# A change to a kernel

A Trainium2 kernel in raw Bass. Each change is traced through the code before it is run; then its result is given, and at the end why.

## The inputs

From the reference program:

~~~python
D_MODEL = 1024
BATCH = 1
SEQ = 512
DEPTH = 2
DEC_BATCH = 8
DEC_SEQ = 4
PAST_LEN = 2048
PAGE_SIZE = 128
H_A = 4
DK_A = 64
DV_A = 128
GATE_RANK = 16
GATE_TAU = 16.0
CHUNK = 64
H_B = 8
P_B = 64
N_B = 64
G_B = 2
CONV_W = 4
D_B = H_B * P_B
CONV_DIM = D_B + 2 * G_B * N_B
POOL_WINDOWS = (2, 4, 8, 16)
POOL_GROUP = 128
D_C = len(POOL_WINDOWS) * POOL_GROUP
POOL_BUF = max(POOL_WINDOWS) - 1
H_D = 8
HD_D = 64
D_D = H_D * HD_D
MOBA_BLOCK = 256
MOBA_TOPK = 3
MOBA_QBLOCK = 32
ROT_DIM = HD_D // 4
ROPE_THETA = 500000.0
N_GROUPS = 4
EXP_PER_GROUP = 8
TOP_FINE = 2
D_EXPERT = 256
D_AB_OUT = H_A * DV_A + D_B
D_CD_OUT = D_C + D_D
DN_ALPHA = (2 * DEPTH) ** 0.25
DN_BETA = (8 * DEPTH) ** -0.25
LN_EPS = 1e-5
RMS_EPS = 1e-6
kernel_name = 'hybrid_gla_ssd_pool_moba_hmoe_step'
~~~

The reference program's inputs, by name, type and shape:

~~~text
x_prompt: float32 [1, 512, 1024]
x_sample: float32 [8, 4, 1024]
state_gla: float32 [8, 4, 64, 128]
state_ssm: float32 [8, 8, 64, 64]
state_conv: float32 [8, 3, 768]
state_pool: float32 [8, 15, 512]
cache_k: float32 [160, 128, 8, 64]
cache_v: float32 [160, 128, 8, 64]
page_table: int32 [8, 16]
ab_w_in: float32 [1024, 2840]
ab_w_gate2: float32 [16, 256]
ab_b_gate: float32 [256]
ab_gla_norm: float32 [128]
ab_conv_w: float32 [4, 768]
ab_conv_b: float32 [768]
ab_dt_bias: float32 [8]
ab_a_log: float32 [8]
ab_d_skip: float32 [8]
ab_ssm_norm: float32 [512]
ab_w_out: float32 [1024, 1024]
cd_w_in: float32 [1024, 2048]
cd_w_pool: float32 [4, 128, 128]
cd_pool_scale: float32 [512]
cd_w_out: float32 [1024, 1024]
moe_w_coarse: float32 [2, 1024, 4]
moe_b_coarse: float32 [2, 4]
moe_w_fine: float32 [2, 4, 1024, 8]
moe_b_fine: float32 [2, 4, 8]
moe_w_gate_up: float32 [2, 4, 8, 1024, 512]
moe_w_down: float32 [2, 4, 8, 256, 1024]
ln_g: float32 [2, 2, 1024]
ln_b: float32 [2, 2, 1024]
~~~

## The kernel

This version passes the check below. Parts that the changes do not touch are left out, as marked.

~~~python
from contextlib import ExitStack
import numpy as np
import concourse.bass as bass
from concourse import mybir
F32 = mybir.dt.float32
I32 = mybir.dt.int32
ALU = mybir.AluOpType
ACT = mybir.ActivationFunctionType
AX = mybir.AxisListType
D = 1024
KD = D // 128
SEQ, NB, NS = 512, 8, 4
NTOK = SEQ + NB * NS
TILES = [(t, 128) for t in range(4)] + [(4, NB * NS)]
ORDER = TILES[4:] + TILES[:4]
ALPHA = 4 ** 0.25
LN_EPS, RMS_EPS = 1e-5, 1e-6
PAST, PAGE, NPG = 2048, 128, 16
# ... lines 19 to 21 left out
NE, SLOT, DE = 32, 64, 256
NPAIR = (NE + (2 * NTOK - NE) // SLOT + 1) // 2
NTILE = 2 * NPAIR
ROWS = 640
FAR = 8192.0
# ... lines 27 to 54 left out
    dest = np.concatenate([tok, tok + ROWS], axis=1)
    parts["dest"] = np.where(np.tile(tok < NTOK, 2), dest - FAR, 0)
# ... lines 57 to 64 left out
    half = 8
# ... lines 66 to 70 left out
    at, cols, out = 0, {}, []
# ... lines 72 to 76 left out
    return np.ascontiguousarray(np.concatenate(out, axis=1)), cols
class Count:
    def __init__(self, eng, sem):
        self.eng, self.sem, self.n = eng, sem, 0
    def add(self, ins):
        ins.then_inc(self.sem, 1)
        self.n += 1
    def wait(self):
        self.eng.wait_ge(self.sem, self.n)
    def step(self, ins):
        self.add(ins)
        self.wait()
class Scope(ExitStack):
# ... lines 90 to 93 left out
    def sb(self, name, shape, dt=F32):
        return self.enter_context(self.nc.sbuf_tensor(f"{self.name}_{name}", shape, dt))
    def ps(self, name, cols=512):
        return self.enter_context(self.nc.psum_tensor(f"{self.name}_psum_{name}", [128, cols], F32))
    def sem(self, name):
        if f"{self.name}_{name}" in self.kept:
            return self.kept[f"{self.name}_{name}"]
        sem = self.enter_context(self.nc.semaphore(f"{self.name}_{name}"))
        self.used.append(sem.num)
        return sem
    def block(self):
        return self.enter_context(self.nc.Block())
def tok0(t):
    return 128 * t
# ... lines 108 to 125 left out
def combine_stage(nc, name, C, X, lng, lnb, y_dram, E, xT=None, rows=None, out=None):
    with Scope(nc, name) as s:
        gb = s.sb("gb", [128, 2, D])
        st, mv = s.sb("st", [128, 5, 2, 6]), s.sb("mv", [128, 5, 2])
        rstd, nmr = s.sb("rstd", [128, 5]), s.sb("nmr", [128, 5])
        y = [w[:, 0:2 * D].rearrange("p (k n) -> p k n", k=2) for w in E.wg[0:5]]
        if xT is not None:
            pt = [s.ps(f"t{i}") for i in range(2)]
        (paired, gb_in, added, dv, var_in, root, mean_in, normed, final, T_in, T_out) = (s.sem(x) for x in (
            "paired", "gb_in", "added", "dve_steps", "var_in", "root", "mean_in", "normed", "final", "T_in", "T_out"))
        y_in = [s.sem(f"y_in{i}") for i in range(5)]
        stored = s.sem("stored") if out else s.sem("rows_stored")
# ... lines 138 to 171 left out
        def _(dve):
            c, V = Count(dve, dv), nc.vector
            def add(i, t, P):
                x = X[:P, t, :]
                dve.wait_ge(paired, i + 1)
                V.scalar_tensor_tensor(out=x, in0=x, scalar=ALPHA, in1=y[t][:P, 0, :], op0=ALU.mult, op1=ALU.add)\
                 .then_inc(added, 1)
                dve.wait_ge(added, i + 1)
                for h in range(2):
                    c.add(V.bn_stats(st[:P, t, h, :], x[:, h * 512:(h + 1) * 512]))
                c.wait()
                c.step(V.bn_aggr(mv[:P, t, :], st[:P, t, :, :].rearrange("p a b -> p (a b)")))
                V.tensor_scalar(rstd[:P, t:t + 1], mv[:P, t, 1:2], LN_EPS, None, ALU.add).then_inc(var_in, 1)
# ... lines 185 to 189 left out
            def affine(i, t, P):
                dve.wait_ge(normed, i + 1)
                if i == 0:
                    dve.wait_ge(gb_in, 32)
                c.step(V.tensor_tensor(X[:P, t, :], X[:P, t, :], gb[:P, 0, :], ALU.mult))
                V.tensor_tensor(X[:P, t, :], X[:P, t, :], gb[:P, 1, :], ALU.add).then_inc(final, 1)
# ... lines 196 to 237 left out
def mixer_ab(nc, A, C, consts, X, xT, pages, kpages, row):
    HALF = NTOK // 2
    with Scope(nc, "ab") as s:
        w = [s.sb(f"w{i}", [128, KD, 512]) for i in range(3)]
        I = MixerInputs(A, s)
# ... lines 243 to 263 left out
        part = [spare[:, 4096 + 512 * i:4608 + 512 * i] for i in range(2)]
# ... lines 265 to 286 left out
        late, stored = s.kept["late_loaded"], s.kept["ab_stored"]
# ... lines 288 to 348 left out
        def _(pe):
# ... lines 350 to 377 left out
            def logits():
# ... lines 379 to 399 left out
            def base(i):
# ... lines 401 to 419 left out
                sums = (lam[:, t, :, :] if t < 4 else lams[:, :, :]).rearrange("p c h -> p (c h)")
                mm(pb[:, 16:16 + n], C("ones")[:P, :], sums, start=True, stop=True)
                for f in range(2):
                    nc.tensor.transpose(pb[:P, 80 + f * 128:80 + (f + 1) * 128], kT[:, f, tk], C("ident"))
                nc.tensor.transpose(pb[:P, 336:464], BT[:, tk], C("ident"))
# ... lines 425 to 430 left out
                    last = nc.tensor.transpose(px[:P, f * 128:(f + 1) * 128], xbcC[:, f, tk], C("ident"))
                last.then_inc(based, 1)
            def rows(i):
# ... lines 434 to 469 left out
            def outputs(i):
# ... lines 471 to 496 left out
                for c in range(2):
                    o, at, tc = slice(64 * c, 64 * c + 64), (2 * t + c) % 3, slice(64 * c, 64 * c + 64)
# ... lines 499 to 528 left out
            def flip(i):
                t, P, tk = tile(i)
                pe.wait_ge(final, i + 1)
                for h in range(2):
                    out = begin(f"f{t}{h}")
                    for c in range(4):
                        last = nc.tensor.transpose(out[:, c * P:(c + 1) * P],
                                                   yo[i % 2][:P, (4 * h + c) * 128:(4 * h + c + 1) * 128], C("ident")[:P, :P])
                    last.then_inc(summed, 1)
# ... lines 538 to 699 left out
        def _(dve):
# ... lines 701 to 728 left out
            def decay(i):
# ... lines 730 to 735 left out
                c.wait()
# ... lines 737 to 784 left out
            def leave(i):
                t, P, tk = tile(i)
                y, o = yo[i % 2][:P, 512:1024], yo[i % 2][:P, 0:512]
                dve.wait_ge(outs, i + 1)
                if t < 4:
                    c.step(V.tensor_tensor(y.rearrange("p (h d) -> p h d", h=8), pr0[:P, :].rearrange("p (h d) -> p h d", h=8),
                                           ecum[i % 2][:P, 0:8].unsqueeze(2).to_broadcast([P, 8, 64]), ALU.mult))
                else:
                    for q in range(4):
                        c.add(V.tensor_tensor(y[:, 128 * q:128 * q + 128].rearrange("p (h d) -> p h d", h=2),
                                              pr0[32 * q:32 * q + 32, 0:128].rearrange("p (h d) -> p h d", h=2),
                                              ecum[i % 2][:P, 2 * q:2 * q + 2].unsqueeze(2).to_broadcast([P, 2, 64]), ALU.mult))
                    c.wait()
                V.tensor_tensor(y, y, pc[:P, :], ALU.add).then_inc(y_out, 1)
                if t < 4:
                    copied(dve, f"r{t}")
                    dve.wait_ge(o_sq, i + 1)
                    V.tensor_tensor(o, px[:P, :], r2[t % 2][:P, :], ALU.mult).then_inc(o_out, 1)
                else:
                    c.step(V.tensor_copy(o, px[:P, :]))
                    for h in range(4):
                        oh = o[:, 128 * h:128 * h + 128]
                        last = V.tensor_tensor(oh, oh, pr1[32 * h:32 * h + 32, 0:128], ALU.add)
                    last.then_inc(o_out, 1)
            def gate(i):
# ... lines 810 to 815 left out
            def settle(i):
# ... lines 817 to 830 left out
                V.scalar_tensor_tensor(out=y, in0=y, scalar=ms[:P, t, 4:5], in1=I.norms[:P, 128:640],
                                       op0=ALU.mult, op1=ALU.mult).then_inc(final, 1)
            def turned(i):
                t, P, tk = tile(i)
                ready(dve, f"f{t}1")
                V.tensor_copy(xT[:, 4:8, tk], bank(f"f{t}1")[:, :4 * P].rearrange("p (c n) -> p c n", c=4)).then_inc(by_dve, 1)
# ... lines 837 to 839 left out
            c.wait()
# ... lines 841 to 869 left out
            c.wait()
# ... lines 871 to 886 left out
            c.wait()
# ... lines 888 to 923 left out
            c.wait()
# ... lines 925 to 953 left out
def rank(V, c, dst, val, gt, eq, lt):
    lead, n = list(val.shape[:-1]), val.shape[-1]
    full = lead + [n, n]
# ... lines 957 to 963 left out
class Experts:
    RING = 3
    def __init__(self, nc, A, M, l):
        self.tokof = M.sb("tokof", [128, NPAIR], I32)
        self.dest = M.sb("dest", [128, NPAIR], I32)
        self.share = M.sb("share", [128, NPAIR])
# ... lines 970 to 975 left out
        self.up_in = [[M.sem(f"up{h}_in{i}") for i in range(self.RING)] for h in range(2)]
        self.down_in = [M.sem(f"down_in{i}") for i in range(self.RING)]
# ... lines 978 to 980 left out
    def load_up(self, eng, i):
        for h in range(2):
            part = slice(2048 * h, 2048 * h + 2048)
# ... lines 984 to 998 left out
        for i in pairs:
            self.load_up(eng, i)
            self.load_down(eng, i)
    def rows(self, pool, xd, i, landed):
# ... lines 1003 to 1015 stand in the diff
        mx4, mx8, v2 = s.sb("mx4", [128, 1]), s.sb("mx8", [128, 1]), s.sb("v2", [128, 1])
        sel, sel4, pick = s.sb("sel", [128, 8]), s.sb("sel4", [128, 8, 4]), s.sb("pick", [128, 8])
# ... lines 1018 to 1024 stand in the diff
        away, ex, rr = s.sb("away", [128, 32]), s.sb("ex", [128, NTILE - NE]), s.sb("rr", [128, 2, 10])
        to = s.sb("to", [128, 2, NPAIR])
# ... lines 1027 to 1049 stand in the diff
                  .then_inc(w_in[h], 16)
            for t in range(4):
# ... lines 1052 to 1059 stand in the diff
                    sp.wait_ge(summed, 10)
                    E.load_up(sp, E.RING - 1)
                sp.wait_ge(final, i + 1)
                sp.dma_start(rows[tok0(t):tok0(t) + P, :], X[:P, t, :]).then_inc(stored, 16)
            E.load_down(sp, E.RING - 1)
            sp.wait_ge(stored, 16 * 5)
        @block.gpsimd
        def _(pool):
            for x in E.xg:
                nc.gpsimd.memset(x[:, :], 0.0).then_inc(blank, 1)
            pool.wait_ge(blank, 2)
            pool.wait_ge(told, 1)
            pool.wait_ge(stored, 16 * 5)
# ... lines 1073 to 1075 left out
        def _(pe):
            def project(i, h, ks):
                t, P = ORDER[i]
                if ks[0] == 0:
                    if i == 0:
                        pe.wait_ge(w_in[h], 16)
                    if 2 * i + h >= 3:
                        pe.wait_ge(added, 2 * i + h - 2)
                if t == 4:
                    last = sum_in_quarters(nc, pp[h], 512, lambda k: mixT[:, k, 512:544], lambda k: w[h][:, k, :])
                else:
                    for k in ks:
                        last = nc.tensor.matmul(pp[(2 * i + h) % 3][:P, :], mixT[:, k, tok0(t):tok0(t) + P],
# ... lines 1089 to 1121 stand in the diff
                                            skip_group_check=True)
# ... lines 1123 to 1176 stand in the diff
                dve.wait_ge(root, i + 1)
# ... lines 1178 to 1183 stand in the diff
                    x = X[:P, t, 512 * h:512 * h + 512]
                    dve.wait_ge(normed, 2 * i + h + 1)
                    c.step(V.tensor_tensor(x, x, gb[:P, 0, 512 * h:512 * h + 512], ALU.mult))
                    last = V.tensor_tensor(x, x, gb[:P, 1, 512 * h:512 * h + 512], ALU.add)
                last.then_inc(final, 1)
# ... lines 1189 to 1198 stand in the diff
                c.step(V.tensor_scalar(r4[:P, :], r4[:P, :], 0.0, None, ALU.is_equal))
                c.step(V.tensor_tensor(sel4[:P, :, :], lf, r4[:P, :].unsqueeze(1).to_broadcast([P, 8, 4]), ALU.mult))
                c.step(V.tensor_reduce(sel[:P, :], sel4[:P, :, :], AX.X, ALU.add))
                rank(V, c, r8[:P, :], sel[:P, :], gt8[:P, :, :], eq8[:P, :, :], lt8[:P, :, :])
                for k in range(2):
                    c.add(V.tensor_scalar(oh[:P, k, :], r8[:P, :], float(k), None, ALU.is_equal))
                c.wait()
                for k in range(2):
                    c.add(V.tensor_tensor(As[:P, k, t, :].rearrange("p (g e) -> p g e", g=4),
                                          r4[:P, :].unsqueeze(2).to_broadcast([P, 4, 8]),
# ... lines 1209 to 1222 stand in the diff
            def position(i):
                t, P = ORDER[i]
# ... lines 1225 to 1246 stand in the diff
            position(4)
            dve.wait_ge(positioned, 5)
            r10, b10 = rsel[:, :, :].rearrange("p k t -> p (k t)"), bsel[:, :, :].rearrange("p k t -> p (k t)")
            c.add(V.tensor_scalar(hi[:, :], r10, SLOT - 0.5, None, ALU.is_gt))
            c.step(V.tensor_tensor(base[:, :], r10, b10, ALU.add))
            c.step(V.tensor_tensor(pos[:, :], hi[:, :], b10, ALU.mult))
            c.step(V.tensor_tensor(base[:, :], base[:, :], pos[:, :], ALU.subtract))
            dve.wait_ge(placed, 1)
# ... lines 1255 to 1259 left out
            c.step(V.tensor_tensor(pos[:, :], asel[:, :], base[:, :], ALU.add))
            c.step(V.tensor_tensor(ge[:, :, :], pos[:, :].unsqueeze(2).to_broadcast([128, 10, NPAIR + 1]),
                                   C("m128").unsqueeze(1).to_broadcast([128, 10, NPAIR + 1]), ALU.is_ge))
            c.add(V.tensor_reduce(rr[:, 0, :], ge[:, :, 1:NPAIR + 1], AX.X, ALU.add))
# ... lines 1264 to 1269 stand in the diff
            c.step(V.tensor_tensor(ssum[:, :], ssum[:, :], pgrp[:, :], ALU.mult))
# ... lines 1271 to 1311 stand in the diff
                for h in range(2):
# ... lines 1313 to 1319 stand in the diff
    NR = E.RING
    main = NE // 2
    parts = ((main, main + 1), (main + 1, NPAIR))
    with Scope(nc, name) as s:
        wg, wd = E.wg, E.wd
# ... lines 1325 to 1327 left out
        Y = [s.sb(f"Y{i}", [128, D]) for i in range(2)]
# ... lines 1329 to 1331 left out
        py = [s.ps(f"y{i}") for i in range(2)]
        wx = [s.sem(f"extra_weights{i}") for i in range(NR)]
        xl = [s.sem(f"rows{i}") for i in range(2)]
        ys = [s.sem(f"kept{i}") for i in range(2)]
        (xt, xta, xtd, gu, sl, hr, ht, htc, dn, ya, ydv) = (s.sem(x) for x in (
# ... lines 1337 to 1341 left out
        def _(pool):
            def rows(i):
                pool.wait_ge(xt, i - 1)
                E.rows(pool, xd, i, xl[i % 2])
            def weights(i):
                pool.wait_ge(gu, i - NR + 1)
                pool.wait_ge(dn, i - NR + 1)
                for a in range(2):
                    at = 2 * (i - main) + a
# ... lines 1351 to 1354 left out
            def scatter(i):
                pool.wait_ge(ya, i + 1)
                pool.wait_ge(ydv, i + 1)
                nc.gpsimd.indirect_dma_start(out=yd, in_=Y[i % 2][:, :], in_offset=None,
                                             out_offset=bass.IndirectOffsetOnAxis(ap=E.dest[:, i:i + 1], axis=0),
                                             bounds_check=2 * ROWS - 1, oob_is_err=False).then_inc(ys[i % 2], 16)
# ... lines 1361 to 1394 left out
        def _(pe):
# ... lines 1396 to 1402 left out
                    last = nc.tensor.transpose(px[j // 4][:, (j % 4) * 128:(j % 4) * 128 + 128], xv[:, j, :], C("ident"))
                last.then_inc(xt, 1)
            def gate_up(i, h):
                if i < main:
                    pe.wait_ge(E.up_in[h][i % NR], 32 * (i // NR + 1))
# ... lines 1408 to 1427 left out
                    last = nc.tensor.transpose(ph[:, j * 128:(j + 1) * 128], hv[:, j, :], C("ident"))
                last.then_inc(ht, 1)
            def down(i):
                if i < main:
                    pe.wait_ge(E.down_in[i % NR], 32 * (i // NR + 1))
# ... lines 1433 to 1461 left out
        def copy_x(i, half, eng, sem):
# ... lines 1463 to 1467 left out
            ins.then_inc(sem, 1)
        def copy_y(i, half, eng, sem):
# ... lines 1470 to 1472 left out
            dst, share = Y[i % 2][:, 512 * half:512 * half + 512], E.share[:, i:i + 1]
            ins = nc.scalar.activation(dst, py[half][:, :], ACT.Copy, scale=share) if half == 0 else \
                nc.vector.tensor_scalar(dst, py[half][:, :], share, None, ALU.mult)
            ins.then_inc(sem, 1)
# ... lines 1477 to 1520 left out
class PageLoads:
# ... lines 1522 to 1527 left out
    def k_plain(self, sp, n):
        G, pq, slot = n // 4, n % 4, n % 2
        for b in range(2):
            for j in range(4):
                at = (4 * G + b) * NPG + 4 * pq + j
# ... lines 1533 to 1536 left out
    def k_gather(self, pool, n):
        G, pq, slot = n // 4, n % 4, n % 2
        for b in range(2, 4):
            for j in range(4):
                at = (4 * G + b) * NPG + 4 * pq + j
# ... lines 1542 to 1545 left out
    def v_gather(self, pool, n):
        G, pq, slot = n // 4, n % 4, n % 2
        for b in range(4):
            at = (4 * G + b) * 4 + pq
# ... lines 1550 to 1552 left out
def mixer_cd(nc, A, C, X, xT, pages, kpages, table):
    mixT = xT
    scale = 64 ** -0.5
    flat = X[:, :, :].rearrange("p t n -> p (t n)")
    S = [flat[:, 2048 * G:2048 * G + 2048] for G in range(2)]
    Q = flat[:, 4096:5120].rearrange("p (b c n) -> p b c n", b=NB, c=4)
    with Scope(nc, "cd") as s:
# ... lines 1560 to 1571 left out
        own, ownT = s.sb("own", [128, 32]), s.sb("ownT", [32, 2, 128])
# ... lines 1573 to 1581 left out
        part = s.sb("part", [128, 512])
        P = [s.sb(f"P{i}", [128, 2, 512]) for i in range(2)] + [S[1][:, 0:1024].rearrange("p (h n) -> p h n", h=2)]
# ... lines 1584 to 1589 left out
        w_in = [s.sem(f"w_in{i}") for i in range(2)]
# ... lines 1591 to 1654 left out
        def _(pe):
# ... lines 1656 to 1659 left out
            def project(x, t):
                j, r = job_of[x, t], "qkv".index(x) % 2
                if t == "part":
                    pe.wait_ge(w_in[r], 16 if x in "qk" else 32)
                out = bank(j)
                if t == "part":
                    for k2 in range(2):
                        for q in range(4):
                            last = nc.tensor.matmul(out[32 * q:32 * q + 32, :], xT[:, 2 * q + k2, 512:544],
                                                    w[r][:, 2 * q + k2, :], start=(k2 == 0), stop=(k2 == 1),
                                                    tile_position=(0, 32 * q))
                elif t == 4:
                    pe.wait_ge(evicted, job_of[x, "part"] + 1)
                    last = nc.tensor.matmul(out[0:32, :], C("sum4"), part[:, :], start=True, stop=True)
                else:
                    for k in range(KD):
                        last = nc.tensor.matmul(out[:, :], xT[:, k, tok0(t):tok0(t) + 128], w[r][:, k, :],
                                                start=(k == 0), stop=(k == KD - 1))
                last.then_inc(jobs, 1)
# ... lines 1679 to 1693 left out
            def turn(x, t):
                i, n = turn_of[x, t], rows_of[t]
                pe.wait_ge(rotated, i + 1)
                if i:
                    pe.wait_ge(turned_c, i)
                for f in range(4):
                    last = nc.tensor.transpose(bc[:, f * n:(f + 1) * n], qk[:n, t, f * 128:(f + 1) * 128],
                                               C("ident")[:n, :n])
                last.then_inc(turned, 1)
            def score(n):
                G, slot = n // 4, n % 2
                if n == 0:
                    pe.wait_ge(q_built, 1)
                pe.wait_ge(k_in[slot], 128 * (n // 2 + 1))
                pe.wait_ge(g_in[slot], 128 * (n // 2 + 1))
                if n:
                    pe.wait_ge(scored_c, score_count(n) - 1)
                for c in range(4):
                    for b in range(4):
                        KT = kv[slot][:, b, :].rearrange("p (j c x) -> p j c x", j=4, c=4)
                        last = nc.tensor.matmul(bd[32 * b:32 * b + 32, :], Q[:, 4 * G + b, c, :], KT[:, :, c, :],
                                                start=(c == 0), stop=(c == 3), tile_position=(0, 32 * b))
                last.then_inc(scored, 1)
# ... lines 1717 to 1736 left out
                        last = nc.tensor.transpose(probs_at(G, q)[:, r * 128:(r + 1) * 128], Pv[:, r, :], C("ident"))
# ... lines 1738 to 1741 left out
                nc.tensor.transpose((bh, bd)[G][0:32, 0:128], own[:, :], C("ident")).then_inc(own_T, 1)
# ... lines 1743 to 1902 left out
        def _(act):
# ... lines 1904 to 1920 left out
            def copy_turned(x, t):
                i, n = turn_of[x, t], rows_of[t]
                act.wait_ge(turned, i + 1)
                half = 0 if x == "q" else 4
# ... lines 1925 to 2047 left out
        def _(dve):
            c, V = Count(dve, dv), nc.vector
            lt8 = C("lt8").rearrange("p (n m) -> p n m", n=8)
            def rotate(x, t):
# ... lines 2052 to 2062 left out
                c.wait()
# ... lines 2064 to 2083 left out
            def soften(G):
                c.wait()
# ... lines 2086 to 2104 left out
            def outputs(G):
                dve.wait_ge(summed, G + 1)
# ... lines 2107 to 2114 left out
            def window(g):
# ... lines 2116 to 2135 left out
                c.wait()
# ... lines 2137 to 2153 left out
            def p_place(f):
                dve.wait_ge(p_out, 4 * f + 4)
                dve.wait_ge(jobs, MJ)
                V.tensor_copy(mixT[:, 4 + f, 0:512], bc[:, :]).then_inc(p_outc, 1)
# ... lines 2158 to 2160 left out
            c.wait()
# ... lines 2162 to 2215 left out
IN = ["x_prompt", "x_sample", "state_gla", "state_ssm", "state_conv", "state_pool", "cache_k", "cache_v",
# ... lines 2217 to 2223 left out
def build(nc, A, cols, ncols):
    xd = nc.dram_tensor("token_rows", [NTOK, D], F32).ap()
    xs = nc.dram_tensor("kept_rows", [NTOK, D], F32).ap()
# ... lines 2227 to 2231 left out
    Scope.used, Scope.kept = [], {n: nc.alloc_semaphore(n) for n in names}
    with Scope(nc, "top") as S:
        X = S.sb("X", [128, 5, D])
        consts = S.sb("consts", [128, ncols])
        xT = S.sb("xT", [128, KD, NTOK])
        lg = S.sb("lg", [128, 5, 36])
        def C(name):
            return consts[:, cols[name][0]:cols[name][1]]
# ... lines 2240 to 2243 left out
        def rows_at(l, t):
            if l:
                return xs[tok0(t):tok0(t) + TILES[t][1], :]
            return A["x_prompt"][0, tok0(t):tok0(t) + 128, :] if t < 4 else A["x_sample"].rearrange("b s d -> (b s) d")
        for l in range(2):
            if l == 1:
                reset_stage(nc)
                mixer_cd(nc, A, C, X, xT, pages, kpages, table)
# ... lines 2252 to 2258 stand in the diff
                              xT=None if l else xT, rows=None if l else xs, out=(A["y_p"], A["y_s"]) if l else None)
def kernel(**inputs):
    import concourse.bacc as bacc
    import concourse.bass_utils as bass_utils
    nc = bacc.Bacc("TRN2", target_bir_lowering=False, num_devices=1)
    table, cols = constants()
    arrays = {n: np.ascontiguousarray(inputs[n]) for n in IN}
    arrays["consts"] = table
    rows = np.concatenate([arrays["x_prompt"].reshape(SEQ, D), arrays["x_sample"].reshape(NB * NS, D)])
# ... lines 2268 to 2279 left out
    w_router = np.concatenate([coarse, fine.transpose(0, 2, 1, 3).reshape(2, D, 32)], axis=2)
    arrays["w_router"] = np.ascontiguousarray(w_router.reshape(2, KD, 128, 36).transpose(0, 2, 1, 3))
    arrays["b_router"] = np.concatenate([arrays.pop("moe_b_coarse"), arrays.pop("moe_b_fine").reshape(2, 32)], axis=1)
    arrays["cache_kT"] = np.ascontiguousarray(arrays.pop("cache_k").reshape(-1, PAGE, 4, 128).transpose(0, 3, 2, 1))\
        .reshape(-1, 128, 512)
    arrays["pool_state_T"] = np.ascontiguousarray(
        arrays.pop("state_pool").reshape(NB, PBUF, 4, 128).transpose(3, 2, 0, 1)).reshape(128, 4 * NB * PBUF)
    arrays["pool_scale_T"] = np.ascontiguousarray(arrays.pop("cd_pool_scale").reshape(4, 128).T)
    gla = arrays.pop("state_gla").reshape(NB, 2, 2, 64, 128).transpose(2, 3, 1, 0, 4)
# ... lines 2289 to 2294 stand in the diff
        A[n] = nc.dram_tensor("in_" + n, a.shape, mybir.dt.from_np(a.dtype), kind="ExternalInput").ap()
        feed["in_" + n] = a
    for n, shape in OUT + TURNED:
        A[n] = nc.dram_tensor("out_" + n, shape, F32, kind="ExternalOutput").ap()
# ... lines 2299 to 2310 left out
    return tuple(np.ascontiguousarray(a) for a in got)
~~~

## The check

Each version is built for the chip and then run in the instruction-level simulator with its race detector on. The run must end, and the outputs must be finite and agree with the reference within bounds. A version can fail by a data race, a semaphore race, a deadlock, NaN or inf, wrong values, a read of memory that it has not written, or a refusal by the build. The simulator fills memory that was never written with NaN and refuses most reads of bytes that still belong to an earlier tile.

## Change 1, to the kernel above

~~~diff
--- before.py
+++ after.py
@@ -1003,13 +1003,15 @@
         pool.indirect_dma_start(out=self.xg[i % 2][:, :], out_offset=None, in_=xd,
                                 in_offset=bass.IndirectOffsetOnAxis(ap=self.tokof[:, i:i + 1], axis=0),
                                 bounds_check=NTOK - 1, oob_is_err=False).then_inc(landed, 16)
-def settle_stage(nc, name, C, X, lng, lnb, mixT, w_dram, l, w_router, b_router, lg, xT, rows, E, back):
+def settle_stage(nc, name, C, X, lng, lnb, ln_T, mixT, w_dram, l, w_router, b_router, lg, xT, rows, E, back):
     with Scope(nc, name) as s:
         gb = E.wd[-1][:, 0:2 * D].rearrange("p (a n) -> p a n", a=2)
         w = E.w_out
         st, mv = s.sb("st", [128, 5, 2, 6]), s.sb("mv", [128, 5, 2])
         rstd, nmr = s.sb("rstd", [128, 5]), s.sb("nmr", [128, 5])
         wr, br = s.sb("wr", [128, KD, 36]), s.sb("br", [128, 36])
+        gbT, wrg = s.sb("gbT", [128, 2, KD]), s.sb("wrg", [128, KD, 36])
+        csum, cbias, shift = s.sb("csum", [128, 36]), s.sb("cbias", [128, 36]), s.sb("shift", [128, 36])
         gt4, eq4 = s.sb("gt4", [128, 4, 4]), s.sb("eq4", [128, 4, 4])
         gt8, eq8 = s.sb("gt8", [128, 8, 8]), s.sb("eq8", [128, 8, 8])
         r4, r8 = s.sb("r4", [128, 4]), s.sb("r8", [128, 8])
@@ -1018,7 +1020,7 @@
         oh = s.sb("oh", [128, 2, 8])
         dif, ssum, pgrp = s.sb("dif", [128, 5, 5]), s.sb("ssum", [128, 5]), s.sb("pg", [128, 5])
         As, A12 = s.sb("As", [128, 2, 5, 32]), s.sb("A12", [128, 5, 32])
-        own = s.sb("own", [128, 2, 32])
+        own, own2 = s.sb("own", [128, 2, 32]), s.sb("own2", [128, 2, 32])
         rsel, bsel = s.sb("rsel", [128, 2, 5]), s.sb("bsel", [128, 2, 5])
         hi, base, asel, pos = (s.sb(x, [128, 10]) for x in ("hi", "base", "asel", "pos"))
         cmpT, tilesT = s.sb("cmpT", [32, 8]), s.sb("tilesT", [32, 1])
@@ -1027,23 +1029,29 @@
         gate = s.sb("gate", [128, 2, 5])
         free = xT[:, :, :].rearrange("p k n -> p (k n)")
         ohr = free[:, 0:1280].rearrange("p (a n) -> p a n", a=10)
-        ci = free[:, 1280:1280 + 20 * NPAIR].rearrange("p (a b n) -> p a b n", a=10, b=2)
-        far = free[:, 2048:2368].rearrange("p (a n) -> p a n", a=10)
-        ge = free[:, 2432:2432 + 10 * (NPAIR + 1)].rearrange("p (a n) -> p a n", a=10)
-        big = free[:, 2816:2816 + 32 * (NTILE - NE)].rearrange("p (a n) -> p a n", n=32)
+        ci = free[:, 1280:1280 + 30 * NPAIR].rearrange("p (a b n) -> p a b n", a=10, b=3)
+        at = 1280 + 30 * NPAIR
+        far = free[:, at:at + 320].rearrange("p (a n) -> p a n", a=10)
+        ge = free[:, at + 320:at + 320 + 10 * (NPAIR + 1)].rearrange("p (a n) -> p a n", a=10)
+        at += 320 + 10 * (NPAIR + 1)
+        big = free[:, at:at + 32 * (NTILE - NE)].rearrange("p (a n) -> p a n", n=32)
         pp = [s.ps(f"p{i}") for i in range(3)]
         pt = [s.ps(f"t{i}") for i in range(2)]
         pm, pr = [s.ps(f"m{i}") for i in range(2)], s.ps("r")
         (gb_in, router_in, summed, added, dv, var_in, root, mean_in, normed, final, T_in, T_out, logits, logit_c,
-         assigned, ranked, counted, positioned, placed, tiled, ex_in, ex_out, onehots, toks, told, blank, stored) = (s.sem(x) for x in (
+         assigned, ranked, counted, positioned, placed, tiled, ex_in, ex_out, onehots, destined, shared, toks, told, blank, stored, scaled, prepared, prepared_c) = (s.sem(x) for x in (
              "gb_in", "router_in", "summed", "added", "dve_steps", "var_in", "root", "mean_in", "normed", "final",
              "T_in", "T_out", "logits", "logits_copied", "assigned", "ranked", "counted", "positioned", "placed", "tiled",
-             "exp_in", "exp_out", "onehots", "toks", "told", "blank", "rows_stored"))
+             "exp_in", "exp_out", "onehots", "destined", "shared", "toks", "told", "blank", "rows_stored", "router_scaled",
+             "router_prepared", "prepared_copied"))
         w_in = [s.sem(f"w_in{h}") for h in range(2)]
         x_in = [s.sem(f"x_in{i}") for i in range(5)]
         block = s.block()
         @block.sync
         def _(sp):
+            sp.dma_start(wr[:, :, :], w_router[l]).then_inc(router_in, 16)
+            sp.dma_start(gbT[:, :, :], ln_T).then_inc(router_in, 16)
+            sp.dma_start(br[:, :], b_router[l].partition_broadcast(128)).then_inc(router_in, 16)
             sp.dma_start(X[0:32, 4, :], back(4)).then_inc(x_in[4], 16)
             for h in range(2):
                 sp.dma_start(w[h][:, :, :], w_dram.rearrange("(k p) n -> p k n", p=128)[:, :, 512 * h:512 * h + 512])\
@@ -1052,8 +1060,6 @@
                 sp.dma_start(X[:, t, :], back(t)).then_inc(x_in[t], 16)
             sp.dma_start(gb[:, 0, :], lng.partition_broadcast(128)).then_inc(gb_in, 16)
             sp.dma_start(gb[:, 1, :], lnb.partition_broadcast(128)).then_inc(gb_in, 16)
-            sp.dma_start(wr[:, :, :], w_router[l]).then_inc(router_in, 16)
-            sp.dma_start(br[:, :], b_router[l].partition_broadcast(128)).then_inc(router_in, 16)
             E.fill(sp, range(E.RING - 1))
             for i, (t, P) in enumerate(ORDER):
                 if i == 4:
@@ -1089,33 +1095,41 @@
                                                 w[h][:, k, :], start=(k == 0), stop=(k == KD - 1))
                 if ks[-1] == KD - 1:
                     last.then_inc(summed, 1)
-            def flip(i):
+            def prepare():
+                pe.wait_ge(scaled, 1)
+                for k in range(KD):
+                    nc.tensor.matmul(pm[0][:, 0:36], C("ones"), wrg[:, k, :], start=(k == 0), stop=(k == KD - 1))
+                for k in range(KD):
+                    last = nc.tensor.matmul(pm[0][:, 36:72], gbT[:, 1, k:k + 1].to_broadcast([128, 128]), wr[:, k, :],
+                                            start=(k == 0), stop=(k == KD - 1))
+                last.then_inc(prepared, 1)
+            def flip(i, h):
                 t, P = ORDER[i]
-                pe.wait_ge(final, i + 1)
+                pe.wait_ge(added, 2 * i + h + 1)
                 if i >= 1:
-                    pe.wait_ge(T_out, i)
-                for c in range(KD):
-                    last = nc.tensor.transpose(pt[c // 4][:, (c % 4) * P:(c % 4 + 1) * P],
-                                               X[:P, t, c * 128:(c + 1) * 128], C("ident")[:P, :P])
+                    pe.wait_ge(T_out, 2 * i + h - 1)
+                for c in range(4):
+                    last = nc.tensor.transpose(pt[h][:, c * P:(c + 1) * P], X[:P, t, (4 * h + c) * 128:(4 * h + c + 1) * 128],
+                                               C("ident")[:P, :P])
                 last.then_inc(T_in, 1)
-            def score(i):
+            def score(i, h):
                 t, P = ORDER[i]
-                pe.wait_ge(T_out, i + 1)
+                pe.wait_ge(T_out, 2 * i + h + 1)
                 if i == 0:
-                    pe.wait_ge(router_in, 32)
+                    pe.wait_ge(prepared_c, 1)
                 if i >= 2:
                     pe.wait_ge(logit_c, i - 1)
-                for k in range(KD):
+                for k in range(4 * h, 4 * h + 4):
                     last = nc.tensor.matmul(pm[i % 2][:P, 0:36], xT[:, k, tok0(t):tok0(t) + P],
-                                            wr[:, k, :], start=(k == 0), stop=(k == KD - 1))
-                last.then_inc(logits, 1)
+                                            wrg[:, k, :], start=(k == 0), stop=(k == KD - 1))
+                if h == 1:
+                    last.then_inc(logits, 1)
             def count(i):
                 pe.wait_ge(assigned, i + 1)
                 if i >= 1:
                     pe.wait_ge(positioned, i)
-                mine, n = A12[:, i, :], 32 if i else 160
-                last = nc.tensor.matmul(pr[:, 32 * i:32 * i + n], C("before"),
-                                        mine if i else A12[:, :, :].rearrange("p t e -> p (t e)"),
+                mine = A12[:, i, :]
+                last = nc.tensor.matmul(pr[:, 32 * i:32 * i + 32], C("before"), mine,
                                         start=(i == 0), stop=(i == 4), skip_group_check=True)
                 for j in range(i + 1, 5):
                     last = nc.tensor.matmul(pr[:, 32 * j:32 * j + 32], C("ones"), mine, start=False, stop=False,
@@ -1123,54 +1137,70 @@
                 last.then_inc(ranked, 1)
             def totals():
                 pe.wait_ge(logit_c, 4)
+                pe.wait_ge(assigned, 5)
                 for i in range(5):
                     last = nc.tensor.matmul(pm[1][0:32, 0:8], A12[:, i, :], C("ones")[:, 0:8], start=(i == 0), stop=(i == 4))
                 last.then_inc(counted, 1)
             full, first, second = range(KD), range(KD // 2), range(KD // 2, KD)
             project(0, 0, full)
             project(0, 1, full)
+            prepare()
             for i in range(1, 5):
-                project(i, 0, full)
+                project(i, 0, first)
+                flip(i - 1, 0)
+                flip(i - 1, 1)
+                project(i, 0, second)
+                score(i - 1, 0)
+                score(i - 1, 1)
                 project(i, 1, first)
-                flip(i - 1)
-                project(i, 1, second)
-                score(i - 1)
                 if i >= 2:
                     count(i - 2)
-            flip(4)
+                if i < 4:
+                    project(i, 1, second)
+            flip(4, 0)
+            project(4, 1, second[:2])
+            score(4, 0)
+            project(4, 1, second[2:])
+            flip(4, 1)
             count(3)
-            score(4)
+            score(4, 1)
+            totals()
             count(4)
-            totals()
             pe.wait_ge(tiled, 1)
             nc.tensor.matmul(pm[0][:, 0:32], tilesT[:, 0:1].to_broadcast([32, 128]), C("before")[0:32, 0:32],
                              start=True, stop=True)
             nc.tensor.matmul(pm[0][:, 32:64], tilesT[:, 0:1].to_broadcast([32, 128]), C("tri_p")[0:32, 0:32],
                              start=True, stop=True).then_inc(placed, 1)
+            pe.wait_ge(destined, 1)
             for n in range(10):
                 if n in (0, 5):
                     pe.wait_ge(onehots, n // 5 + 1)
-                last = nc.tensor.matmul(pm[1][:, 0:2 * NPAIR], ohr[:, n, :],
-                                        ci[:, n, :, :].rearrange("p a n -> p (a n)"), start=(n == 0), stop=(n == 9))
+                last = nc.tensor.matmul(pm[1][:, 0:NPAIR], ohr[:, n, :], ci[:, n, 2, :], start=(n == 0), stop=(n == 9))
+            last.then_inc(toks, 1)
+            pe.wait_ge(shared, 1)
+            for n in range(10):
+                last = nc.tensor.matmul(pr[:, 0:NPAIR], ohr[:, n, :], ci[:, n, 1, :], start=(n == 0), stop=(n == 9))
             last.then_inc(toks, 1)
         @block.vector
         def _(dve):
             c, V = Count(dve, dv), nc.vector
             lt8 = C("lt8").rearrange("p (n m) -> p n m", n=8)
-            def add(i):
+            def add(i, h):
                 t, P = ORDER[i]
-                dve.wait_ge(x_in[t], 16)
-                for h in range(2):
-                    dve.wait_ge(summed, 2 * i + h + 1)
-                    x = X[:P, t, 512 * h:512 * h + 512]
-                    sums = [(pp[(2 * i + h) % 3][:P, :], x)]
-                    if t == 4:
-                        sums = [(pp[h][32 * q:32 * q + 32, 0:128], x[:, 128 * q:128 * q + 128]) for q in range(4)]
-                    for f, part in sums:
-                        last = V.scalar_tensor_tensor(out=part, in0=part, scalar=ALPHA, in1=f, op0=ALU.mult, op1=ALU.add)
-                    last.then_inc(added, 1)
-                    dve.wait_ge(added, 2 * i + h + 1)
-                    c.add(V.bn_stats(st[:P, t, h, :], x))
+                if h == 0:
+                    dve.wait_ge(x_in[t], 16)
+                dve.wait_ge(summed, 2 * i + h + 1)
+                x = X[:P, t, 512 * h:512 * h + 512]
+                sums = [(pp[(2 * i + h) % 3][:P, :], x)]
+                if t == 4:
+                    sums = [(pp[h][32 * q:32 * q + 32, 0:128], x[:, 128 * q:128 * q + 128]) for q in range(4)]
+                for f, part in sums:
+                    last = V.scalar_tensor_tensor(out=part, in0=part, scalar=ALPHA, in1=f, op0=ALU.mult, op1=ALU.add)
+                last.then_inc(added, 1)
+                dve.wait_ge(added, 2 * i + h + 1)
+                c.add(V.bn_stats(st[:P, t, h, :], x))
+            def spread(i):
+                t, P = ORDER[i]
                 c.wait()
                 c.step(V.bn_aggr(mv[:P, t, :], st[:P, t, :, :].rearrange("p a b -> p (a b)")))
                 V.tensor_scalar(rstd[:P, t:t + 1], mv[:P, t, 1:2], LN_EPS, None, ALU.add).then_inc(var_in, 1)
@@ -1178,6 +1208,19 @@
                 c.step(V.reciprocal(rstd[:P, t:t + 1], rstd[:P, t:t + 1]))
                 V.tensor_scalar(nmr[:P, t:t + 1], mv[:P, t, 0:1], rstd[:P, t:t + 1], -1.0, ALU.mult, ALU.mult)\
                  .then_inc(mean_in, 1)
+                dve.wait_ge(mean_in, i + 1)
+                if i == 0:
+                    dve.wait_ge(prepared, 1)
+                    c.add(V.tensor_copy(csum[:, :], pm[0][:, 0:36]))
+                    V.tensor_tensor(cbias[:, :], pm[0][:, 36:72], br[:, :], ALU.add).then_inc(prepared_c, 1)
+                    c.wait()
+                    dve.wait_ge(prepared_c, 1)
+                else:
+                    dve.wait_ge(logit_c, i)
+                c.step(V.scalar_tensor_tensor(out=shift[:P, :], in0=csum[:P, :], scalar=nmr[:P, t:t + 1], in1=cbias[:P, :],
+                                              op0=ALU.mult, op1=ALU.add))
+            def affine(i):
+                t, P = ORDER[i]
                 if i == 0:
                     dve.wait_ge(gb_in, 32)
                 for h in range(2):
@@ -1189,10 +1232,8 @@
             def choose(i):
                 t, P = ORDER[i]
                 dve.wait_ge(logits, i + 1)
-                if i == 0:
-                    dve.wait_ge(router_in, 32)
-                V.tensor_tensor(lg[:P, t, :], pm[i % 2][:P, 0:36], br[:P, :], ALU.add)\
-                 .then_inc(logit_c, 1)
+                V.scalar_tensor_tensor(out=lg[:P, t, :], in0=pm[i % 2][:P, 0:36], scalar=rstd[:P, t:t + 1], in1=shift[:P, :],
+                                       op0=ALU.mult, op1=ALU.add).then_inc(logit_c, 1)
                 dve.wait_ge(logit_c, i + 1)
                 lc, lf = lg[:P, t, 0:4], lg[:P, t, 4:36].rearrange("p (g e) -> p e g", g=4)
                 rank(V, c, r4[:P, :], lc, gt4[:P, :, :], eq4[:P, :, :], lt8[:P, 0:4, 0:4])
@@ -1209,14 +1250,17 @@
                                           oh[:P, k, :].unsqueeze(1).to_broadcast([P, 4, 8]), ALU.mult))
                 c.wait()
                 V.tensor_tensor(A12[:P, i, :], As[:P, 0, t, :], As[:P, 1, t, :], ALU.add).then_inc(assigned, 1)
+            def leave(i):
+                t, P = ORDER[i]
+                lc = lg[:P, t, 0:4]
                 c.add(V.tensor_reduce(mx4[:P, :], lc, AX.X, ALU.max))
                 c.add(V.tensor_reduce(mx8[:P, :], sel[:P, :], AX.X, ALU.max))
                 c.step(V.tensor_tensor(pick[:P, :], sel[:P, :], oh[:P, 1, :], ALU.mult))
                 c.add(V.tensor_tensor(dif[:P, t, 0:4], lc, mx4[:P, :].to_broadcast([P, 4]), ALU.subtract))
                 c.step(V.tensor_reduce(v2[:P, :], pick[:P, :], AX.X, ALU.add))
                 c.step(V.tensor_tensor(dif[:P, t, 4:5], v2[:P, :], mx8[:P, :], ALU.subtract))
-                if i >= 2:
-                    dve.wait_ge(positioned, i - 1)
+            def start_of(i):
+                t, P = ORDER[i]
                 bs = C("e64").unsqueeze(1).to_broadcast([128, 2, 32])
                 c.step(V.tensor_tensor(own[:, :, :], As[:, :, t, :], bs, ALU.mult))
                 c.step(V.tensor_reduce(bsel[:, :, t], own[:, :, :], AX.X, ALU.add))
@@ -1225,22 +1269,32 @@
                 dve.wait_ge(ranked, i + 1)
                 if i >= 1:
                     dve.wait_ge(positioned, i)
-                c.step(V.tensor_tensor(own[:, :, :], As[:, :, t, :],
+                c.step(V.tensor_tensor(own2[:, :, :], As[:, :, t, :],
                                        pr[:, 32 * i:32 * i + 32].unsqueeze(1).to_broadcast([128, 2, 32]), ALU.mult))
-                V.tensor_reduce(rsel[:, :, t], own[:, :, :], AX.X, ALU.add).then_inc(positioned, 1)
+                V.tensor_reduce(rsel[:, :, t], own2[:, :, :], AX.X, ALU.add).then_inc(positioned, 1)
             for z in (lg[:, :, :], As[:, :, :, :], A12[:, :, :], dif[:, :, :]):
                 c.add(V.memset(z, 0.0))
             c.wait()
-            add(0)
+            dve.wait_ge(router_in, 48)
+            V.tensor_tensor(wrg[:, :, :], wr[:, :, :], gbT[:, 0, :].unsqueeze(2).to_broadcast([128, KD, 36]), ALU.mult)\
+             .then_inc(scaled, 1)
+            add(0, 0)
+            add(0, 1)
+            spread(0)
             for i in range(1, 5):
-                add(i)
+                affine(i - 1)
+                add(i, 0)
+                choose(i - 1)
+                leave(i - 1)
+                start_of(i - 1)
                 if i >= 2:
                     position(i - 2)
-                choose(i - 1)
+                add(i, 1)
+                spread(i)
+            choose(4)
             position(3)
-            choose(4)
-            c.step(V.tensor_copy(pick[0:1, 0:1], pick[0:1, 1:2]))
-            V.tensor_copy(pick[0:1, 2:3], pick[0:1, 1:2]).then_inc(ex_in, 1)
+            affine(4)
+            start_of(4)
             dve.wait_ge(counted, 1)
             c.step(V.tensor_tensor(cmpT[:, :], pm[1][0:32, 0:8], C("m64")[0:32, :], ALU.is_gt))
             V.tensor_reduce(tilesT[:, :], cmpT[:, :], AX.X, ALU.add).then_inc(tiled, 1)
@@ -1264,6 +1318,21 @@
             c.step(V.tensor_tensor(ci[:, :, 0, :], ge[:, :, 0:NPAIR], ge[:, :, 1:NPAIR + 1], ALU.subtract))
             c.add(V.scalar_tensor_tensor(out=rr[:, 1, :], in0=rr[:, 0, :], scalar=-128.0, in1=pos[:, :],
                                          op0=ALU.mult, op1=ALU.add))
+            c.wait()
+            for half in range(2):
+                a = slice(5 * half, 5 * half + 5)
+                V.tensor_tensor(ohr[:, a, :], rr[:, 1, a].unsqueeze(2).to_broadcast([128, 5, 128]),
+                                C("iota").unsqueeze(1).to_broadcast([128, 5, 128]), ALU.is_equal).then_inc(onehots, 1)
+                if half == 0:
+                    V.tensor_tensor(ci[:, :, 2, :], ci[:, :, 0, :], C("dest").unsqueeze(2).to_broadcast([128, 10, NPAIR]),
+                                    ALU.mult).then_inc(destined, 1)
+            leave(4)
+            c.step(V.tensor_copy(pick[0:1, 0:1], pick[0:1, 1:2]))
+            V.tensor_copy(pick[0:1, 2:3], pick[0:1, 1:2]).then_inc(ex_in, 1)
+            dve.wait_ge(toks, 1)
+            c.step(V.tensor_scalar(to[:, 0, :], pm[1][:, 0:NPAIR], FAR, None, ALU.add))
+            c.step(V.tensor_scalar(to[:, 1, :], to[:, 0, :], ROWS - 0.5, -float(ROWS), ALU.is_gt, ALU.mult))
+            V.tensor_tensor(E.tokof[:, :], to[:, 0, :], to[:, 1, :], ALU.add).then_inc(told, 1)
             dve.wait_ge(ex_out, 1)
             c.step(V.tensor_reduce(ssum[:, :], dif[:, :, 0:4], AX.X, ALU.add))
             c.step(V.tensor_scalar(pgrp[:, :], dif[:, :, 4], 1.0, None, ALU.add))
@@ -1271,41 +1340,26 @@
             c.step(V.reciprocal(gate[:, 0, :], ssum[:, :]))
             c.step(V.tensor_tensor(gate[:, 0, :], gate[:, 0, :], C("valid"), ALU.mult))
             c.step(V.tensor_tensor(gate[:, 1, :], gate[:, 0, :], dif[:, :, 4], ALU.mult))
-            c.step(V.tensor_tensor(ci[:, :, 1, :], ci[:, :, 0, :],
-                                   gate[:, :, :].rearrange("p k t -> p (k t)").unsqueeze(2).to_broadcast([128, 10, NPAIR]),
-                                   ALU.mult))
-            c.step(V.tensor_tensor(ci[:, :, 0, :], ci[:, :, 0, :],
-                                   C("dest").unsqueeze(2).to_broadcast([128, 10, NPAIR]), ALU.mult))
-            for half in range(2):
-                a = slice(5 * half, 5 * half + 5)
-                V.tensor_tensor(ohr[:, a, :], rr[:, 1, a].unsqueeze(2).to_broadcast([128, 5, 128]),
-                                C("iota").unsqueeze(1).to_broadcast([128, 5, 128]), ALU.is_equal).then_inc(onehots, 1)
+            V.tensor_tensor(ci[:, :, 1, :], ci[:, :, 0, :],
+                            gate[:, :, :].rearrange("p k t -> p (k t)").unsqueeze(2).to_broadcast([128, 10, NPAIR]),
+                            ALU.mult).then_inc(shared, 1)
+            c.add(V.tensor_copy(E.dest[:, :], to[:, 0, :]))
             ends = pm[0][:, 32:64]
             c.add(V.tensor_copy(E.extra[:, :], ends[0:1, 31:32]))
             c.step(V.tensor_tensor(big[:, :, :], ends.unsqueeze(1).to_broadcast([128, NTILE - NE, 32]),
                                    C("tile").unsqueeze(2).to_broadcast([128, NTILE - NE, 32]), ALU.is_le))
-            dve.wait_ge(toks, 1)
-            c.step(V.tensor_scalar(to[:, 0, :], pm[1][:, 0:NPAIR], FAR, None, ALU.add))
-            c.step(V.tensor_scalar(to[:, 1, :], to[:, 0, :], ROWS - 0.5, -float(ROWS), ALU.is_gt, ALU.mult))
-            V.tensor_tensor(E.tokof[:, :], to[:, 0, :], to[:, 1, :], ALU.add).then_inc(told, 1)
-            c.add(V.tensor_copy(E.dest[:, :], to[:, 0, :]))
-            c.add(V.tensor_copy(E.share[:, :], pm[1][:, NPAIR:2 * NPAIR]))
             c.step(V.tensor_reduce(ex[:, :], big[:, :, :], AX.X, ALU.add))
             c.step(V.tensor_scalar(ex[:, :], ex[:, :], NE - 1.0, 128.0, ALU.min, ALU.mult))
             c.step(V.tensor_scalar(E.widx[:, :], ex[:, :], C("pidx"), float(l * NE * 128), ALU.add, ALU.add))
+            dve.wait_ge(toks, 2)
+            V.tensor_copy(E.share[:, :], pr[:, 0:NPAIR])
         @block.scalar
         def _(act):
-            def turn(i):
-                t, P = ORDER[i]
-                act.wait_ge(T_in, i + 1)
+            for i, (t, P) in enumerate(ORDER):
                 for h in range(2):
-                    last = nc.scalar.activation(xT[:, 4 * h:4 * h + 4, tok0(t):tok0(t) + P],
-                                                pt[h][:, :4 * P].rearrange("p (c n) -> p c n", c=4), ACT.Copy)
-                last.then_inc(T_out, 1)
-            for i in range(5):
-                if i:
-                    turn(i - 1)
-                t, P = ORDER[i]
+                    act.wait_ge(T_in, 2 * i + h + 1)
+                    nc.scalar.activation(xT[:, 4 * h:4 * h + 4, tok0(t):tok0(t) + P],
+                                         pt[h][:, :4 * P].rearrange("p (c n) -> p c n", c=4), ACT.Copy).then_inc(T_out, 1)
                 act.wait_ge(var_in, i + 1)
                 nc.scalar.activation(rstd[:P, t:t + 1], rstd[:P, t:t + 1], ACT.Sqrt).then_inc(root, 1)
                 act.wait_ge(mean_in, i + 1)
@@ -1313,7 +1367,6 @@
                     x = X[:P, t, 512 * h:512 * h + 512]
                     nc.scalar.activation(x, x, ACT.Identity, bias=nmr[:P, t:t + 1], scale=rstd[:P, t:t + 1])\
                       .then_inc(normed, 1)
-            turn(4)
             act.wait_ge(ex_in, 1)
             nc.scalar.activation(dif[:, :, :], dif[:, :, :], ACT.Exp).then_inc(ex_out, 1)
 def expert_stage(nc, name, C, E, xT, xd, yd):
@@ -2252,7 +2305,7 @@
             reset_stage(nc)
             with Scope(nc, f"m{l}") as M:
                 E = Experts(nc, A, M, l)
-                settle_stage(nc, f"n{l}0", C, X, A["ln_g"][l, 0], A["ln_b"][l, 0], xT, A["cd_w_out" if l else "ab_w_out"],
+                settle_stage(nc, f"n{l}0", C, X, A["ln_g"][l, 0], A["ln_b"][l, 0], A["ln_T"][l], xT, A["cd_w_out" if l else "ab_w_out"],
                              l, A["w_router"], A["b_router"], lg, xT, xd, E, lambda t: rows_at(l, t))
                 expert_stage(nc, f"e{l}", C, E, xT, xd, yd)
                 combine_stage(nc, f"n{l}1", C, X, A["ln_g"][l, 1], A["ln_b"][l, 1], yd, E,
@@ -2289,6 +2342,8 @@
     arrays["state_gla_T"] = np.ascontiguousarray(gla).reshape(128, 2, NB, 128)
     ssm = arrays.pop("state_ssm").reshape(NB, 2, 4, 64, 64).transpose(1, 4, 0, 2, 3)
     arrays["state_ssm_T"] = np.ascontiguousarray(ssm).reshape(128, NB, 256)
+    arrays["ln_T"] = np.ascontiguousarray(np.stack([arrays["ln_g"][:, 0], arrays["ln_b"][:, 0]], axis=1)
+                                          .reshape(2, 2, KD, 128).transpose(0, 3, 1, 2))
     A = {}
     feed = {}
     for n, a in arrays.items():
~~~

### Trace

1. Hunks in order.
 - Signature gains `ln_T`. New SBUF: gbT, wrg, csum, cbias, shift, own2.
 - `free` views: ci gets a third plane; far, ge and big move.
 - Semaphores: destined, shared, scaled, prepared, prepared_c are added.
 - SP: router loads go first, with gbT, so router_in reaches 48.
 - PE: `prepare`, flip and score by halves, narrower first `count`, new order, token and share sums split over pm[1] and pr.
 - DVE: add, spread, affine, choose, leave, start_of split; new tail.
 - ACT: copies each half, then normalizes.
 - Host: array `ln_T`.

2. Names and shapes. The tuple holds 32 variables and 32 names. `ln_T` is stacked to (2,2,1024), reshaped to (2,2,8,128), transposed to (2,128,2,8); `ln_T[l]` is [128,2,8], matching gbT. Channel k*128+p agrees with `w_router`'s reshape. PSUM stays 3+2+2+1 = 8 banks. SBUF growth is 64+1152+432+256 = 1904 bytes per partition; the rest of the total cannot be formed from the printed lines.

3. Views of `free`. NPAIR = (32+16+1)//2 = 24, NTILE = 48. ohr 0:1280, ci 1280:2000, far 2000:2320, ge 2320:2570, big 2570:3082; xT holds 8*544 = 4352. No view overlaps another. The first writes to them follow `dve.wait_ge(placed, 1)` or later, and placed is raised after every score on PE, whose matmuls complete in program order by the Trainium skill's TensorE page. Closed.

4. Algebra. wrg = gamma*wr. Raw x through wrg gives S; csum sums wrg over all channels; cbias = beta·wr + br. Logits become rstd*S + (csum*nmr + cbias), with nmr = -mean*rstd. This is the router on the normalized, affine row. `C("ones")` gives 128 output rows, and the step-0 lhsT has the form of `tilesT[:, 0:1].to_broadcast`.

5. Start. Does prepare read loaded bytes? DVE waits router_in 48, the full total of three DMAs, writes wrg and raises scaled; PE waits scaled 1. The second `start=True` in pm[0] comes when the first group is complete; it clears bits, not data. DVE reads both parts after prepared. score(0,0) waits prepared_c 1, whose increment sits on the second read; the csum copy stands ahead of it in the strict FIFO of VectorE. `c.wait()` and the prepared_c wait cover csum and cbias before shift.

6. Is X flipped raw before ACT overwrites it? flip(i,h) waits `added` 2i+h+1. ACT waits T_in 2i+1 and 2i+2 before its in-place normalization, and affine waits `normed`. DVE's bn_stats is waited on in spread, before mean_in. So every raw reader finishes first.

7. xT is also mixT. For i=0..3 both projections of the tile precede flip on PE. For i=4, flip(4,0) follows project(4,1,first), k 0..3. ACT then writes planes 0:4 while k 4..7 are read: disjoint. flip(4,1) waits added 10, which needs summed 10 from `second[2:]` (k 6,7). `second[:2]` ends at 5, so no extra summed. Closed.

8. PSUM reuse. pt[h]: flip(i,h) waits T_out 2i+h-1, exactly the copy of flip(i-1,h); for i=4, 7 and 8. pp: job 3 waits added 1, job 5 added 3, job 9 added 7. pm: score(2) waits logit_c 1, score(4) logit_c 3. totals waits logit_c 4 before pm[1]; placed follows tiled, after choose(4) has read pm[0].

9. Deadlock, first trip. flip(0,0) needs added 1, flip(0,1) added 2: DVE has both before spread(0). ACT gets T_in 2 and then var_in 1, giving root. prepared_c follows, score(0) runs, and choose(0) gets logits 1. DVE add(1,0) needs normed 2 and summed 3; both arrive without it.

10. Middle trip, i=3. flip(2,1) needs added 6; DVE reaches add(2,1) after choose(1) (logits 2, issued in PE trip 2) and position(0) (ranked 1, count(0), same trip). count(1) needs assigned 2 and positioned 1. No cycle.

11. End. flip(4,1) needs added 10: DVE passed choose(3), position(2) (ranked 3 from PE trip 4) and add(4,1). spread(4) needs root 5, from T_in 10. count(3) needs assigned 4 and positioned 3. score(4,1) gives logits 5; choose(4) gives assigned 5; totals and, after positioned 4, count(4) proceed. Tiled, placed and ranked 5 follow.

12. Narrow count. With i=0 only columns 0:32 carry start=True. Are 32:160 stale? The Trainium skill's PSUM page states that this flag clears bits over the whole 2 KiB bank on the quadrants written, and the output covers 128 partitions. The first `ones` matmul per block therefore overwrites; later ones add. Removed zeros contributed nothing. count(i) waits positioned i, so the bank is not read meanwhile.

13. DVE scratch. shift is written in spread(i) after choose(i-1) and read in choose(i). rstd is stepped after reciprocal. own2 is rewritten only after positioned i. leave(4) runs late, but sel, oh and lg still hold tile 4; only own, own2 and index buffers changed. ex_in follows, so Exp sees the finished dif.

14. Tail. Token matmuls wait destined 1 and onehots 1, 2; ci plane 2 derives from plane 0 after its step. told depends on toks 1. The share sum waits shared, raised after DVE's last old read of pr; toks 2 guards E.share. No loop: shared needs toks 1 and ex_out, both earlier.

15. The last `V.tensor_copy(E.share...)` carries no increment. Could the next stage read early? Later DVE work such as copy_x stands behind it in FIFO, and copy_y needs the chain through it. Its pr read before the next PSUM tile rests on the block's end, whose code is not printed; no printed line shows a fault.

16. SP: load_up waits summed 10, load_down follows final 5, so w and gb are unread by then.

17. Weighing: no certain fault appears. The riskiest new access is ACT's write of xT planes 0:4 during the last projection, closed by `project(4, 1, second[:2])` using k 4 and 5 only. Unseen SBUF space and block end leave some doubt. Forecast: it passes.

Verdict before the run: it passes the check (chance of passing: 84 in 100).

### Result

The version passed the check.

## Why change 1 passed

A near version failed with a data race:

~~~text
RaceCondition: Single-core race (core 0)
WRITE(n00_A12) without proper synchronization with prior op READ(n00_A12) which is PE instruction #898, but this WRITE is only synchronized with PE instructions through #893.
Prior Instruction I-1971 :  PE Matmult wait:S[n00_assigned]>=1 out=[dt.float32@n00_psum_r_set:[[512, 128], [1, 160]]] in=[dt.float32@n00_A12_set:[[160, 128], [1, 160]], dt.float32@top_consts_set+1312:[[2056, 128], [1, 128]]] start_tensor_calc=True stop_tensor_calc=False tile_size=(128, 128) tile_position=(0, 0) 
[cut]
~~~

From that version to this one:

~~~diff
--- before.py
+++ after.py
@@ -1129,7 +1129,6 @@
                 if i >= 1:
                     pe.wait_ge(positioned, i)
-                mine, n = A12[:, i, :], 32 if i else 160
-                last = nc.tensor.matmul(pr[:, 32 * i:32 * i + n], C("before"),
-                                        mine if i else A12[:, :, :].rearrange("p t e -> p (t e)"),
+                mine = A12[:, i, :]
+                last = nc.tensor.matmul(pr[:, 32 * i:32 * i + 32], C("before"), mine,
                                         start=(i == 0), stop=(i == 4), skip_group_check=True)
                 for j in range(i + 1, 5):
~~~

The easiest break was the reordering of `choose` and `position`. In the kernel before the change, `position(i - 2)` with `dve.wait_ge(ranked, i + 1)` ran ahead of `choose(i - 1)`, so count(0) had finished before choose(1) wrote `A12[:P, 1, :]`. The new DVE loop runs `choose(i - 1)` first, so that wait comes too late.

The near version's count(0) still read all five blocks of A12; the message shows the 160-column read. choose(1) waits for logits 2 from score(1, 1). PE then issues `project(2, 1, first)`, four matmuls, and count(0). That fits the message: synchronized through #893, then four instructions, then the reader, #898. The message names the A12 write only as a WRITE; choose(1) as its source is likely, from this count.

The deciding rule is in the code and the message: a wait covers only what precedes its increment. Here `mine = A12[:, i, :]` confines count(i) to the block covered by `pe.wait_ge(assigned, i + 1)`, which no later `choose` rewrites; `totals` reads all blocks after `pe.wait_ge(assigned, 5)`. Columns 32:160 still start correctly because, by the Trainium skill's PSUM page, the first flag clears the whole bank's bits.

On a chip. No chip run of this version is shown, and a pass in the simulator leaves that open.

The trace in hindsight. The forecast was right, but the main risk was not closed. Step 12 checked only the output side of the narrowed matmul; the read of A12 against choose(1) was never tested, though step 10 had placed choose(1) before position(0). Step 17 therefore names another access as riskiest.

Step 13 is false in "only own, own2 and index buffers changed": between choose(4) and leave(4), affine(4) also writes X, start_of(4) writes bsel, position writes rsel, and cmpT and tilesT are written. None of these is an input of leave.

Steps 15 and 16 rest on left-out code: block end, copy_x, and where `E.w_out` lies. The pass settles the SBUF total and, for the simulator, the final share copy.

To carry over. When a reordering moves a wait behind a later tile's write, check every matmul operand that spans several tiles' blocks: its read must be confined to blocks already complete, or ordered before the next block's write.
